# A change to a kernel

A Trainium2 kernel in raw Bass. Each change is traced through the code before it is run; then its result is given, and at the end why.

## The inputs

From the reference program:

~~~python
D_MODEL = 1024
BATCH = 1
SEQ = 512
DEPTH = 1
CHUNK = 64
HEAD_DIM = 64
A_HEADS = 4
IDX_HEADS = 4
IDX_DIM = 64
TOPK_MAX = 256
A_QBLOCK = 64
B_HEADS = 4
B_PREV_CHUNKS = 8
B_REL_PAST = 256
B_REL_FUTURE = CHUNK - 1
B_REL_SIZE = B_REL_PAST + B_REL_FUTURE + 1
C_HEADS = 4
C_KV_HEADS = 2
WINDOW = 128
C_PREV_CHUNKS = WINDOW // CHUNK - 1
D_HEADS = 4
SB_QBLOCK = 128
T5_BUCKETS = 32
T5_MAX_DIST = 128
T5_HEADS = A_HEADS + C_HEADS
N_BRANCH = 4
BRANCH_WIDTH = 4 * HEAD_DIM
D_FF = -(-(8 * D_MODEL) // (3 * 256)) * 256
ALPHA = (2 * DEPTH) ** 0.25
BETA = (8 * DEPTH) ** -0.25
LN_EPS = 1e-5
NEG_INF = -1e30
IN_WIDTH = sum(IN_SIZES)
kernel_name = 'hybrid_chunk_streaming_block'
_drawn_inputs = setup_inputs
def setup_inputs(seed: int = 0) -> dict:
    key = jax.random.key(seed)
    ks = jax.random.split(key, 14)
    def nrm(k, shape, scale):
        return jax.random.normal(k, shape, jnp.float32) * scale
    return {
        'x': nrm(ks[0], (BATCH, SEQ, D_MODEL), 1.0),
        'w_in': nrm(ks[1], (DEPTH, D_MODEL, IN_WIDTH), D_MODEL ** -0.5),
        'rel_bias_b': nrm(ks[2], (DEPTH, B_REL_SIZE, B_HEADS), 0.5),
        'sinks_c': nrm(ks[3], (DEPTH, C_HEADS), 1.0),
        'w_branch': nrm(ks[4], (DEPTH, N_BRANCH, BRANCH_WIDTH, D_MODEL), BETA * BRANCH_WIDTH ** -0.5),
        'w_out': nrm(ks[5], (DEPTH, D_MODEL, D_MODEL), BETA * D_MODEL ** -0.5),
        'ln_mix_g': 1.0 + nrm(ks[6], (DEPTH, D_MODEL), 0.02),
        'ln_mix_b': nrm(ks[7], (DEPTH, D_MODEL), 0.02),
        'w_ffn_in': nrm(ks[8], (DEPTH, D_MODEL, 2 * D_FF), D_MODEL ** -0.5),
        'w_ffn_out': nrm(ks[9], (DEPTH, D_FF, D_MODEL), BETA * D_FF ** -0.5),
        'ln_ffn_g': 1.0 + nrm(ks[10], (DEPTH, D_MODEL), 0.02),
        'ln_ffn_b': nrm(ks[11], (DEPTH, D_MODEL), 0.02),
        't5_table': nrm(ks[12], (T5_BUCKETS, T5_HEADS), 0.5),
    }
def setup_inputs(seed=0):
    import zlib
    import numpy as np
    out = dict(_drawn_inputs(seed))
    spreads = {}
    factors = {'rel_bias_b': 5.977,
     'sinks_c': 22.656,
     'ln_mix_b': 2.751,
     'ln_ffn_g': 8.556,
     'ln_ffn_b': 8.278,
     't5_table': 3.354}
    for name, (base, spread) in spreads.items():
        noise = np.random.default_rng([zlib.crc32(name.encode()), seed]).standard_normal(out[name].shape)
        drawn = base * np.exp(spread * noise) if base else spread * noise
        out[name] = jnp.asarray(drawn.astype(out[name].dtype))
    for name, factor in factors.items():
        out[name] = (out[name] * factor).astype(out[name].dtype)
    return out
~~~

## The kernel

This version passes the check below. Parts that the changes do not touch are left out, as marked.

~~~python
from contextlib import ExitStack
import concourse.bass as bass
from concourse import mybir
SEQ, D_MODEL = 512, 1024
P = 128
HEAD = 64
HEADS = 4
D_FF = 2816
ALPHA = 2.0 ** 0.25
LN_EPS = 1e-5
TOPK = 128
NEG = -1e30
# ... lines 13 to 18 left out
KT = D_MODEL // P
TOK = SEQ // P
CHUNK_COLS = 2048
CW = CHUNK_COLS // KT
FT = D_FF // P
PAIRS = D_FF // CW
# ... lines 25 to 37 left out
PIECES = [(k, k + 1) for k in range(KT - 2)] + [(KT - 2, KT)]
VALUE_PIECES = [(0, 1), (1, 2), (2, 4), (4, KT)]
VALUES_AT = {k: i for i, (k, _) in enumerate(VALUE_PIECES)}
OUT0 = N_SLOTS
# ... lines 42 to 47 stand in the diff
         + [("A", h, s) for h, s in enumerate((24, 25, 26, 29))])
UNIT_AT = {s: n for n, (kind, _, s) in enumerate(UNITS) if kind != "I"}
ROUNDS = {5: 7, 6: 2, 7: 6, 8: 1, 9: 6, 10: 1, 11: 6, 13: 1, 14: 1, 15: 2, 16: 2, 17: 1, 18: 2, 19: 3, 20: 3, 21: 3,
          22: 1}
assert sum(ROUNDS.values()) == 3 * (TOPK // 8)
MASK_SLOT = 22
HALF = [slice(0, SEQ // 2), slice(SEQ // 2, SEQ)]
# ... lines 55 to 82 left out
    return sum(banks_of(k) for k, _, _ in UNITS[:n])
def stage2_banks_before(n):
    return sum(banks_of(k) for k, _, _ in UNITS[:n] if k != "I")
# ... lines 86 to 106 left out
    return next(i for i, (_, w) in enumerate(SLOTS) if w == what)
def layer_program(nc, stream, xT, x, t5T, relR, sinks, g1c, b1c, g1, b1, g2, b2, out):
    f32, f32r, bf16 = mybir.dt.float32, mybir.dt.float32r, mybir.dt.bfloat16
    ACT, ALU, AX = mybir.ActivationFunctionType, mybir.AluOpType, mybir.AxisListType
    K = 1024
    base = -(-nc.sbuf_base // 32) * 32
    def at(name, offset, shape, dt):
        return nc.alloc_sbuf_tensor_at(name, shape, dt, offset=base + int(offset))
    x_hi = at("x_hi", 0, [P, KT, SEQ], f32r)
    x_lo = at("x_lo", 16 * K, [P, KT, SEQ], f32r)
    raw = at("raw", 32 * K, [P, 2, CHUNK_COLS], f32)
    w_all = at("w_all", 48 * K, [P, 6, CHUNK_COLS], f32r)
    w_hi, w_lo = w_all[:, 0:2], w_all[:, 2:4]
    R = 80 * K
# ... lines 121 to 123 left out
    def parts_of(c):
        return (early_hi, early_lo) if home(c) is None else (w_hi[:, home(c)], w_lo[:, home(c)])
# ... lines 126 to 138 left out
    pT_hi = at("pT_hi", R + 78 * K, [P, 1280], f32r)
    pT_lo, v_odd, o_sum = {}, {}, {}
    for kinds, first, summed in (("D", R + 88 * K, R + 95 * K), ("B", R + 28 * K, R + 46 * K), ("CA", R + 61 * K, R + 46 * K)):
        for kind in kinds:
            pT_lo[kind] = at(f"pT_lo_{kind}", first, [P, 1280], f32r)
            v_odd[kind] = at(f"v_stack_{kind}1", first + 5 * K, [P, TOK, P], f32r)
            o_sum[kind] = at(f"o_sum_{kind}", summed, [P, SEQ], f32)
    sel = at("sel", R + 83 * K, [P, 1280], f32)
    y_hi = at("y_hi", R + 38 * K, [P, KT, SEQ], f32r)
# ... lines 148 to 153 stand in the diff
    o_hi = at("o_hi", R + 104 * K, [P, 2, 2, SEQ], f32r)
    o_lo = at("o_lo", R + 112 * K, [P, 2, 2, SEQ], f32r)
    vec_t5 = at("vec_t5", R + 104 * K, [2 * HEADS, 640], f32)
    vec_rel = at("vec_rel", R + 107 * K, [HEADS, 640], f32)
    t5_sb = at("t5_sb", R + 110 * K, [2 * HEADS, 32], f32)
    rel_sb = at("rel_sb", R + 111 * K, [HEADS, REL_PAST + REL_FUTURE + 1], f32)
# ... lines 160 to 165 stand in the diff
    ident = at("ident", M, [P, P], f32)
    ident_bf = at("ident_bf", M + 512, [P, P], bf16)
    not_causal = at("not_causal", M + 768, [P, P], bf16)
# ... lines 169 to 172 left out
    for kinds, even_first, odd in (("ID", R + 36 * K, R + 98 * K), ("B", R + 36 * K, R + 22 * K),
                                   ("CA", R + 8 * K, R + 10 * K)):
        for kind in kinds:
# ... lines 176 to 205 left out
    log_var = tiny("log_var", 13, [P, TOK])
    part_mean = tiny("part_mean", 14, [P, 1])
    offset = tiny("offset", 15, [P, 2])
# ... lines 209 to 214 stand in the diff
        banks = [ctx.enter_context(nc.psum_tensor(f"bank{i}", [P, 512], f32)) for i in range(8)]
        prod, score, obank = banks[0:4], banks[4:7], banks[7]
        def sem(name):
            return ctx.enter_context(nc.semaphore(name))
        raw_loaded = [sem("raw_loaded_even"), sem("raw_loaded_odd")]
# ... lines 220 to 234 left out
        hi_ready, lo_ready = sem("hi_ready"), sem("lo_ready")
        out_chunk_done, ffn_chunk_done, merged = sem("out_chunk_done"), sem("ffn_chunk_done"), sem("merged")
# ... lines 237 to 251 left out
        x1_hi_ready, x1_lo_ready, x1_scaled = sem("x1_hi_ready"), sem("x1_lo_ready"), sem("x1_scaled")
        gate_done, up_done = sem("gate_done"), sem("up_done")
        tanh_ready, gated, hidden_ready, h_hi_ready, h_lo_ready = (
            sem("tanh_ready"), sem("gated"), sem("hidden_ready"), sem("h_hi_ready"), sem("h_lo_ready"))
        ffn_done, out_ready, norm_half_ready = sem("ffn_done"), sem("out_ready"), sem("norm_half_ready")
        gain_ready, fin_half_ready = sem("gain_ready"), sem("fin_half_ready")
        end_hi_ready, end_lo_ready = sem("end_hi_ready"), sem("end_lo_ready")
# ... lines 259 to 264 stand in the diff
            if kind == "C":
                return t[:, h % 2], t[:, 2], HEAD * (h // 2)
            if kind == "I":
                return t[:, h // 2], t[:, 2], HEAD * (h % 2)
            return t[:, h // 2], t[:, 2 + h // 2], HEAD * (h % 2)
        def stack_rows(kind, h):
            row = head_rows(kind, h)[2]
            return slice(row, row + HEAD), slice(HEAD - row, 2 * HEAD - row)
# ... lines 273 to 278 left out
            return v_odd[UNITS[n][0]] if n % 2 else v_even
        def bias_keys(kind, h, width):
            return bias[kind][:, h, 0:width][:, ::-1]
# ... lines 282 to 291 stand in the diff
            if c < OUT0:
                eng.wait_ge(tile_done, TILE0[c + 1])
            elif c < FIN0 - 1:
                eng.wait_ge(out_chunk_done, c - OUT0 + 1)
            elif c == FIN0 - 1:
                eng.wait_ge(mix_done, 2 * TOK)
            elif c < FOUT0:
                eng.wait_ge((gate_done, up_done)[(c - FIN0) % 2], 2 * ((c - FIN0) // 2 + 1))
            else:
                eng.wait_ge(ffn_chunk_done, c - FOUT0 + 1)
        def load_values(eng, i):
            k, end = VALUE_PIECES[i]
            eng.dma_start(by_tile(raw, 0)[:, k:end, 0:CVW],
                          stream[0].rearrange("p (k n) -> p k n", k=KT)[:, k:end, 0:CVW]).then_inc(values_loaded[i], 16)
        def values_of(w, i):
            k, end = VALUE_PIECES[i]
            return by_tile(w, 0)[:, k:end, 0:P]
        def third_piece(w, i):
            k, end = VALUE_PIECES[i]
            return w[:, CW * k:CW * end]
        @block.sync
        def _(sp):
            def load_third(i):
                done = third_loaded[i] if i < len(third_loaded) else raw_loaded[0]
                sp.dma_start(third_piece(early_raw, i), third_piece(stream[2], i)).then_inc(done, 16)
            sp.dma_start(xraw[:, 0:1, :], xT[:, 0:1, :]).then_inc(x_loaded[0], 16)
            for i, (k, end) in enumerate(PIECES):
                s = slice(CW * k, CW * end)
                if i and k in VALUES_AT:
                    load_values(sp, VALUES_AT[k])
                sp.dma_start(raw[:, 1, s], stream[1, :, s]).then_inc(first_loaded[i], 16)
                if i:
                    sp.dma_start(xraw[:, k:end, :], xT[:, k:end, :]).then_inc(x_loaded[i], 16)
                if k in VALUES_AT:
# ... lines 326 to 335 stand in the diff
            sp.wait_ge(out_ready, TOK)
            sp.dma_start(out[P * (TOK - 1):, 0:512], result[:, TOK - 1, 0:512]).then_inc(stored, 16)
            sp.wait_ge(out_ready, TOK + 2)
            sp.dma_start(out[P * (TOK - 1):, 768:], result[:, TOK - 1, 768:]).then_inc(stored, 16)
            sp.wait_ge(stored, 16 * (TOK + 2))
        @block.gpsimd
        def _(pool):
            steps = [0]
            def step(ins):
                steps[0] += 1
                ins.then_inc(pool_step, 1)
            def step_wait():
                pool.wait_ge(pool_step, steps[0])
# ... lines 349 to 353 left out
            step_wait()
# ... lines 355 to 367 left out
            lo = -(SEQ - 1)
            for a, b, bucket in t5_ranges(lo, P):
                first, end = VL - (b - lo), VL - (a - lo)
# ... lines 371 to 378 left out
            step_wait()
# ... lines 380 to 382 left out
            for tile, row, width in ((bias["B"], 2 * HEADS, 512), (bias["C"], HEADS, 256), (bias["A"], 0, 512)):
                first = vec_dram.offset + row * VL + 1
                pool.dma_start(tile[:], bass.AP(vec_dram.tensor, first, [[1, P], [VL, HEADS], [1, width]])).then_inc(bias_loaded, 16)
# ... lines 386 to 392 left out
            pool.dma_start(resid[:], x.rearrange("(t p) n -> p t n", p=P)).then_inc(resid_loaded, 16)
            wait_used(pool, N_SLOTS - 1)
            pool.dma_start(ln_g[:], bass.AP(g1.tensor, g1.offset, [[0, P], [1, D_MODEL]])).then_inc(ln1_loaded, 16)
            pool.dma_start(ln_b[:], bass.AP(b1.tensor, b1.offset, [[0, P], [1, D_MODEL]])).then_inc(ln1_loaded, 16)
            pool.wait_ge(ln1_loaded, 32)
            def root(tok):
                pool.wait_ge(squares_ready, tok + 1)
                pool.tensor_scalar(var_eps[:, tok:tok + 1], squares[:, tok:tok + 1], 1.0 / D_MODEL, LN_EPS, ALU.mult,
                                   ALU.add).then_inc(var_ready, 1)
                pool.wait_ge(var_ready, tok + 1)
# ... lines 403 to 413 stand in the diff
            def step(ins):
                steps[0] += 1
                ins.then_inc(act_step, 1)
            def step_wait():
                act.wait_ge(act_step, steps[0])
            def high(c):
                s = c % 2
                act.wait_ge(raw_loaded[s], 16 * (c // 2))
                wait_used(act, {PAIR + 1: 2, PAIR + 2: PAIR - 1}.get(c, c - 2))
                act.activation(parts_of(c)[0], raw[:, s, :], ACT.Copy).then_inc(hi_ready, 1)
            def empty_tile(c, j):
# ... lines 425 to 428 left out
                if kind == "G":
                    branch, quarter = what
                    if what == SLOTS[-1][1]:
                        act.activation(probs[:, 512 * j:512 * (j + 1)], src[:], ACT.Tanh, scale=0.5).then_inc(act_emptied, 1)
# ... lines 433 to 553 left out
            for i, (k, end) in enumerate(PIECES):
# ... lines 555 to 564 left out
                copy = act.activation(w_hi[:, 1, s], raw[:, 1, s], ACT.Copy)
# ... lines 566 to 632 left out
            def norm(tok, width=D_MODEL):
                act.wait_ge(rstd_ready, tok + 1)
                v = resid[:, tok, 0:width]
                act.activation(v, v, ACT.Identity, scale=rstd[:, tok:tok + 1], bias=shift[:, tok:tok + 1]).then_inc(norm_ready, 1)
# ... lines 637 to 642 left out
            def x1_high(half, first, end):
                for k in range(first, end):
                    act.wait_ge(x1t_ready, KT * half + k + 1)
                    act.activation(x_hi[:, k, HALF[half]], x1t[:, k, HALF[half]], ACT.Copy).then_inc(x1_hi_ready, 1)
# ... lines 647 to 652 left out
            high(FIN0)
# ... lines 654 to 656 left out
            high(FIN0 + 1)
            norm(3, D_MODEL // 2)
            def high_of(c, s, loads, used, count):
# ... lines 660 to 666 stand in the diff
                    high_of(FIN0 + 1 + 2 * p, (FIN0 + 1) % 2, p + (FIN0 + 1) // 2, up_done, 2 * p)
                for j in range(2):
                    act.wait_ge(gate_done, 2 * p + (j + 1))
# ... lines 670 to 689 stand in the diff
                step_wait()
                act.activation(rstd[:, one], log_var[:, one], ACT.Exp, scale=-0.5).then_inc(root_ready, 1)
            act.wait_ge(consts_ready, 1)
# ... lines 693 to 714 left out
        def _(dve):
            steps = [0]
            def step(ins):
                steps[0] += 1
                ins.then_inc(dve_step, 1)
            def step_wait():
                dve.wait_ge(dve_step, steps[0])
            def low(c, s=None):
                hi, lo = parts_of(c) if s is None else (w_hi[:, 1 - s], w_lo[:, 1 - s])
                s = c % 2 if s is None else s
                dve.wait_ge(hi_ready, c)
                dve.tensor_tensor(lo, raw[:, s, :], hi.bitcast(f32), ALU.subtract).then_inc(lo_ready, 1)
# ... lines 727 to 760 left out
            def index_unit(n):
                h = UNITS[n][1]
                dve.wait_ge(cvw_ready, 1)
                for b, r in enumerate((3, 2, 1)):
# ... lines 765 to 770 left out
                    else:
                        dve.wait_ge(index_used, 3 * (h - 1) + b + 1)
                        ins = dve.scalar_tensor_tensor(sel[:, s], probs[:, s], weight, sel[:, s], ALU.mult, ALU.add)
                    ins.then_inc(index_used, 1)
                if h == HEADS - 1:
                    dve.wait_ge(index_used, 3 * HEADS)
                    for b, r in enumerate((3, 2, 1)):
                        end = b * 512 + P * (r + 1)
# ... lines 779 to 881 left out
            for i, (k, end) in enumerate(PIECES):
# ... lines 883 to 901 left out
                part = dve.tensor_tensor(w_lo[:, 1, s], raw[:, 1, s], w_hi[:, 1, s].bitcast(f32), ALU.subtract)
# ... lines 903 to 911 left out
            for t in range(1, N_SLOTS):
# ... lines 913 to 980 left out
                if t == MASK_SLOT:
                    for b, r in enumerate((3, 2, 1)):
                        s = slice(b * 512, b * 512 + P * (r + 1))
                        last = dve.tensor_scalar(sel[:, s], sel[:, s], TAKEN / 2, NEG * UNSCALE, ALU.is_gt, ALU.mult)
                    step(last)
                    step_wait()
            for k in range(EARLY):
                y_low(k)
            for k in range(EARLY, KT):
                late_gate(k)
# ... lines 991 to 1001 stand in the diff
                                  ALU.add, ALU.mult).then_inc(mean_ready, 1)
            def refine(n, tok):
                one = slice(tok, tok + 1)
                if n:
                    if tok == TOK - 1:
                        dve.wait_ge(rest_var_ready, 2)
                        step(dve.tensor_tensor(var_eps[:, one], rest_var[:], offset[:, 0:1], ALU.subtract))
# ... lines 1009 to 1011 left out
                    step_wait()
                dve.wait_ge(root_ready, TOK * n + tok + 1)
                step(dve.scalar_tensor_tensor(newton[:, one], rstd[:, one], var_eps[:, one], rstd[:, one], ALU.mult, ALU.mult))
                step_wait()
                if n:
                    dve.scalar_tensor_tensor(rstd[:, one], newton[:, one], -3.0, rstd[:, one], ALU.add,
                                             ALU.mult).then_inc(rstd_ready, 1)
                    return
                step(dve.tensor_scalar(newton[:, one], newton[:, one], -0.5, 1.5, ALU.mult, ALU.add))
                step_wait()
                step(dve.tensor_tensor(rstd[:, one], rstd[:, one], newton[:, one], ALU.mult))
                step_wait()
                dve.tensor_tensor(shift[:, one], neg_mean[:, one], rstd[:, one], ALU.mult).then_inc(rstd_ready, 1)
            dve.wait_ge(resid_loaded, 16)
            def x1_turned(half):
                for k in range(KT):
                    dve.wait_ge(turned, 4 * half + k // 2 + 1)
                    first = SEQ // 2 * (k % 2)
                    dve.tensor_scalar(x1t[:, k, HALF[half]], banks[4 * half + k // 2][:, first:first + SEQ // 2], g1_col[:, k:k + 1],
                                      b1_col[:, k:k + 1], ALU.mult, ALU.add).then_inc(x1t_ready, 1)
            def x1_low(half, first, end):
                for k in range(first, end):
                    dve.wait_ge(x1_hi_ready, KT * half + k + 1)
                    dve.tensor_tensor(x_lo[:, k, HALF[half]], x1t[:, k, HALF[half]], x_hi[:, k, HALF[half]].bitcast(f32),
                                      ALU.subtract).then_inc(x1_lo_ready, 1)
# ... lines 1037 to 1046 left out
            dve.wait_ge(hi_ready, FIN0)
            for half in range(2):
                if half:
                    row_means(mix_done, 3)
                s = slice(CHUNK_COLS // 2 * half, CHUNK_COLS // 2 * (half + 1))
                dve.tensor_tensor(w_lo[:, 1 - fin, s], raw[:, fin, s], w_hi[:, 1 - fin, s].bitcast(f32),
                                  ALU.subtract).then_inc(lo_ready if half else fin_half_ready, 1)
            x1_low(0, KT // 2, KT)
            refine(0, TOK - 1)
# ... lines 1056 to 1062 stand in the diff
                    x1_low(1, 0, KT)
                for j in range(2):
# ... lines 1065 to 1070 stand in the diff
                        scale_rows(tok)
                for j in range(2):
                    dve.wait_ge(up_done, 2 * p + (j + 1))
# ... lines 1074 to 1079 stand in the diff
                                      h_hi[:, bass.ds(2 * p + j, 1), :].bitcast(f32), ALU.subtract).then_inc(h_lo_ready, 1)
            def scale_rows(tok):
                if tok == 0:
                    dve.wait_ge(turned, KT)
                    dve.wait_ge(ln1_loaded, 32)
                step(dve.tensor_tensor(resid[:, tok, :], resid[:, tok, :], ln_g[:], ALU.mult))
# ... lines 1086 to 1098 stand in the diff
                                              ALU.add, ALU.mult))
            def finish(tok, s=slice(0, D_MODEL)):
                dve.wait_ge(rstd_ready, TOK + tok + 1)
                step_wait()
                dve.scalar_tensor_tensor(result[:, tok, s], result[:, tok, s], rstd[:, tok:tok + 1], ln_b[:, s],
                                         ALU.mult, ALU.add).then_inc(out_ready, 1)
# ... lines 1105 to 1117 stand in the diff
            last = slice(TOK - 1, TOK)
            step(end_sum(0))
            step_wait()
            dve.tensor_scalar(part_mean[:], sums[:, 0, last], -2.0 / D_MODEL, None, ALU.mult).then_inc(part_mean_ready, 1)
# ... lines 1122 to 1124 left out
            dve.tensor_scalar(neg_mean[:, last], sums[:, 0, last], sums[:, 1, last], -1.0 / D_MODEL,
                              ALU.add, ALU.mult).then_inc(mean_ready, 1)
            dve.wait_ge(mean_ready, 2 * TOK)
            dve.wait_ge(part_squares_ready, 1)
            dve.tensor_scalar(offset[:, 1:2], part_squares[:, 0:1], 1.0 / D_MODEL, LN_EPS, ALU.mult, ALU.add).then_inc(part_var_ready, 1)
# ... lines 1130 to 1134 left out
        def _(pe):
            PARTS = ((0, 0), (0, 1), (1, 0))
# ... lines 1137 to 1156 left out
            def first_chunks():
                tiles = ([columns(0, 0, P, CW)] + [columns(1, P * j, P, CW) for j in range(2)]
                         + [columns(None, P * j, P, CW) for j in range(2)])
                homes = [*prod, score[2]]
# ... lines 1161 to 1249 left out
            def unit_scores(n):
# ... lines 1251 to 1263 left out
                for tiles in order:
                    for r in tiles:
                        b, col, k0, width = score_place(kind, r)
# ... lines 1267 to 1277 left out
            def unit_stage2(n):
# ... lines 1279 to 1284 left out
                for bank_keys in order:
                    for kb in bank_keys:
                        b, col, q0, width = key_place(kind, kb)
                        for r in range(q0 // P, (q0 + width) // P):
                            pb, pcol, k0, _ = score_place(kind, r)
                            p0 = pb * 512 + pcol + P * kb - k0
                            c0 = col + P * r - q0
# ... lines 1292 to 1336 left out
            def turn(half):
# ... lines 1338 to 1348 left out
            def last_chunks_by_tokens(tile, c0, n_chunks, chunk_signal, done, left_ready):
                pe.wait_ge(lo_ready, c0 + n_chunks - 2)
                pe.wait_ge(left_ready, 2 * n_chunks)
                for tok in range(TOK):
# ... lines 1353 to 1356 left out
                    if tok == TOK - 1:
                        ins.then_inc(chunk_signal, 1)
                    order = [(half, kk) for half in range(2) for kk in range(2)]
                    if tok == 0:
                        order = [(half, kk) for kk in range(2) for half in range(2)]
                    for half, kk in order:
                        if tok == 0 and half == 0:
                            pe.wait_ge(end_lo_ready, kk + 1)
                        for n in range(len(PARTS)):
# ... lines 1366 to 1383 stand in the diff
                                    ins = tile(j, tok, kk, n, half)
                    ins.then_inc(chunk_signal, 1)
                if before_last is None:
                    last_chunks_by_tokens(tile, c0, n_chunks, chunk_signal, done, left_ready)
                    return
                for j, tok in [(0, 0), (0, 1), (1, 0), (1, 1), (0, 2), (1, 2), (0, 3), (1, 3)]:
                    j += n_chunks - 2
                    if tok == 0:
                        pe.wait_ge(lo_ready, c0 + j)
                        pe.wait_ge(left_ready, 2 * j + 2)
                    if j == n_chunks - 2 and tok == TOK - 1:
                        before_last()
                    for half in range(2):
                        for kk in range(2):
                            for n in range(len(PARTS)):
                                ins = tile(j, tok, kk, n, half)
                        if j == n_chunks - 1:
                            ins.then_inc(done, 1)
                    if j == n_chunks - 2 and tok == TOK - 1:
                        ins.then_inc(chunk_signal, 1)
            pe.wait_ge(dve_emptied, EMPTIED_BY.count("dve"))
            pe.wait_ge(probsT_ready, stage2_banks_before(len(UNITS)))
            pe.wait_ge(o_lo_ready, HEADS * len(BRANCH_ORDER))
            rows_product(OUT0, KT // 2, (y_hi, y_lo), out_chunk_done, mix_done, y_lo_ready,
                         lambda: pe.wait_ge(act_emptied, EMPTIED_BY.count("act")), lambda: turn(0))
            def x1_tiles(which, half, tiles=(0, 1)):
                w = [columns(home(FIN0 + which), P * j, P, CW) for j in range(2)]
                early, late = range(KT // 2), range(KT // 2, KT)
                steps = ([(0, 0, k) for k in range(KT)] + [(0, 1, k) for k in early] + [(1, 0, k) for k in range(KT)]
                         + [(0, 1, k) for k in late])
                for n, (a, b, k) in enumerate(steps):
                    pe.wait_ge(x1_lo_ready if b else x1_hi_ready, KT * half + k + 1)
                    if n == 0:
                        pe.wait_ge(hi_ready, FIN0 + which)
                    if n == KT + KT // 2:
                        if which == 0 and half == 0:
                            pe.wait_ge(fin_half_ready, 1)
                        else:
                            pe.wait_ge(lo_ready, FIN0 + which)
                    if n == 2 * KT and which == 0 and half == 0:
                        pe.wait_ge(lo_ready, FIN0)
                    for j in tiles:
                        if n == 0 and half == 0:
                            pe.wait_ge(x1t_ready, 2 * (2 * which + j + 1))
                        ins = pe.matmul(banks[2 * which + j][:, HALF[half]], w[j][a](k), (x_hi, x_lo)[b][:, k, HALF[half]],
# ... lines 1429 to 1435 stand in the diff
                    x1_tiles(1, 0, (0,))
                    x1_tiles(0, 1)
                    x1_tiles(1, 1, (0,))
                    products(banks[3][:], columns(home(FIN0 + 1), P, P, CW), x_all, range(KT)).then_inc(up_done, 1)
                    return
                for which, signal, freed in ((0, gate_done, gated), (1, up_done, hidden_ready)):
                    pe.wait_ge(lo_ready, 2 * p + (FIN0 + which))
                    for j in range(2):
                        if not early:
                            pe.wait_ge(freed, 2 * p + (j - 3))
# ... lines 1446 to 1454 stand in the diff
def kernel(**inputs):
    import numpy as np
    import concourse.bacc as bacc
# ... lines 1458 to 1461 left out
    every = slice(None)
# ... lines 1463 to 1466 left out
    stream = np.zeros((N_CHUNKS, P, CHUNK_COLS), np.float32)
    for c, (kind, what) in enumerate(SLOTS):
# ... lines 1469 to 1507 left out
~~~

## The check

Each version is built for the chip and then run in the instruction-level simulator with its race detector on. The run must end, and the outputs must be finite and agree with the reference within bounds. A version can fail by a data race, a semaphore race, a deadlock, NaN or inf, wrong values, a read of memory that it has not written, or a refusal by the build. The simulator fills memory that was never written with NaN and refuses most reads of bytes that still belong to an earlier tile.

## Change 1, to the kernel above

~~~diff
--- before.py
+++ after.py
@@ -42,6 +42,14 @@
 FIN0 = OUT0 + 4
 FOUT0 = FIN0 + 2 * PAIRS
 N_CHUNKS = FOUT0 + FT // 2
+BLOCKED = 8
+N_LOADS = N_CHUNKS + BLOCKED
+PLAIN0 = FOUT0 + 2 * BLOCKED
+FIRST_PASS = ((2, 1, (4, 5)), (1, 0, (6, 7)), (0, 3, (0, 1)), (3, 2, (2, 3)))
+SECOND_PASS = ((0, 0, (4, 5)), (2, 2, (6, 7)), (1, 1, (0, 1)))
+ADDS = ((0, 0, 0, 1, True), (1, 0, 0, 1, False), (1, 1, 1, 1, True), (2, 0, 0, 1, False), (2, 1, 0, 1, True),
+        (3, 0, 0, -1, False), (3, 0, 1, 1, True),
+        (4, 1, 0, 1, False), (4, 1, 1, -1, False), (5, 0, 1, 1, False), (5, 1, 1, 1, False), (6, 1, 1, 1, False))
 INDEX_SLOT = 3
 UNITS = ([("I", h, INDEX_SLOT + h // 2) for h in range(4)] + [("D", h, 6 + 2 * h) for h in range(4)]
          + [("B", h, 13 + h) for h in range(4)] + [("C", h, 18 + i) for i, h in enumerate((0, 2, 1, 3))]
@@ -148,6 +156,14 @@
     y_lo = at("y_lo", R + 54 * K, [P, KT, SEQ], f32r)
     h_hi = at("h_hi", R, [P, FT, SEQ], f32r)
     h_lo = at("h_lo", R + 44 * K, [P, FT, SEQ], f32r)
+    h_hi4, h_lo4 = [h[:].rearrange("p t (b n) -> p (t b) n", b=2) for h in (h_hi, h_lo)]
+    mixed = at("mixed", R + 80 * K, [P, 5, 256], f32)
+    g_hi = at("g_hi", R + 85 * K, [P, 3, 256], f32r)
+    g_lo = at("g_lo", R + 116 * K, [P, 3, 256], f32r)
+    g_back = at("g_back", 0, [P, 5, 2, 3, 256], f32r)
+    spare = at("spare", R + 112 * K, [P, CHUNK_COLS], f32)
+    kept = [at(f"kept{i}", R + 4 * K * j + 44 * K * lo, [P, 2, 512], f32)
+            for i, (j, lo) in enumerate(((3, 0), (3, 1), (4, 0), (4, 1), (5, 0), (5, 1), (6, 0)))]
     xraw = at("xraw", R + 88 * K, [P, KT, SEQ], f32)
     gates = at("gates", R + 88 * K, [P, KT, SEQ], f32)
     resid = at("resid", R + 88 * K, [P, TOK, D_MODEL], f32)
@@ -160,6 +176,7 @@
     ln_g = at("ln_g", R + 104 * K, [P, D_MODEL], f32)
     ln_b = at("ln_b", R + 108 * K, [P, D_MODEL], f32)
     swi = at("swi", R + 112 * K, [P, 2, SEQ], f32)
+    swi4 = swi[:].rearrange("p t (b n) -> p (t b) n", b=2)
     result = at("result", 32 * K, [P, TOK, D_MODEL], f32)
     x1t = at("x1t", R + 72 * K, [P, KT, SEQ], f32)
     M = R + 120 * K
@@ -209,6 +226,7 @@
     part_squares = tiny("part_squares", 16, [P, 2])
     rest_var = tiny("rest_var", 17, [P, 1])
     VL = SEQ + P
+    g_dram = nc.dram_tensor("second_pass_lefts", (2 * BLOCKED, P, 3, 256), f32r, kind="Internal").ap()
     vec_dram = nc.dram_tensor("bias_vectors", (3 * HEADS, VL), f32, kind="Internal").ap()
     ctx = ExitStack()
     with ctx:
@@ -259,6 +277,10 @@
         part_mean_ready, end_sum_ready = sem("part_mean_ready"), sem("end_sum_ready")
         part_squares_ready, rest_var_ready = sem("part_squares_ready"), sem("rest_var_ready")
         part_var_ready = sem("part_var_ready")
+        spare_loaded, sums_ready = sem("spare_loaded"), sem("sums_ready")
+        mixed_ready, g_hi_ready, g_lo_ready, g_stored = sem("mixed_ready"), sem("g_hi_ready"), sem("g_lo_ready"), sem("g_stored")
+        g_loaded = [sem(f"g_loaded{j}") for j in range(BLOCKED)]
+        part_done, part_taken = sem("part_done"), sem("part_taken")
         block = ctx.enter_context(nc.Block())
         def head_rows(kind, h):
             t = qk[kind]
@@ -282,10 +304,24 @@
         def ffn_pairs(eng, pair):
             pair(0, 0, first=True, early=True)
             pair(1, 1, early=True)
-            with eng.Fori(2, PAIRS - 1, 2) as p:
+            with eng.Fori(2, BLOCKED, 2) as p:
                 pair(p, 0)
                 pair(p + 1, 1)
-            pair(PAIRS - 1, 0)
+            for p in range(BLOCKED, PAIRS):
+                pair(p, p % 2, plain=True)
+        def raw_of(q):
+            if q < 2:
+                return raw[:, 1 - q], raw_loaded[1 - q], 16 * ((FOUT0 + q) // 2)
+            i, turn = (1, 0, 2)[(q - 2) % 3], (q - 2) // 3
+            if i == 2:
+                return spare, spare_loaded, 16 * (turn + 1)
+            return raw[:, i], raw_loaded[i], 16 * ((FOUT0 + 1 - i) // 2 + turn + 1)
+        def width_of(q):
+            return 1536 if BLOCKED <= q < 2 * BLOCKED else CHUNK_COLS
+        def g_parts(j):
+            if j < 5:
+                return g_back[:, j, 0], g_back[:, j, 1]
+            return h_hi4[:, 4 * (j - 5):4 * (j - 5) + 3, :], h_lo4[:, 4 * (j - 5):4 * (j - 5) + 3, :]
         def by_tile(w, s):
             return w[:, s, :].rearrange("p (k n) -> p k n", k=KT)
         def wait_used(eng, c):
@@ -326,10 +362,17 @@
                     load_third(VALUES_AT[k])
             sp.wait_ge(lo_ready, 1)
             sp.dma_start(raw[:, 1, :], stream[3]).then_inc(raw_loaded[1], 16)
-            with sp.Fori(4, N_CHUNKS - 1, 2) as c:
+            with sp.Fori(4, FOUT0 + 1, 2) as c:
                 for j in range(2):
                     sp.wait_ge(lo_ready, c - 2 + j)
                     sp.dma_start(raw[:, j, :], stream[bass.ds(c + j, 1)].rearrange("a p n -> p (a n)")).then_inc(raw_loaded[j], 16)
+            for q in range(1, N_LOADS - FOUT0):
+                place, loaded, _ = raw_of(q)
+                if q == 4:
+                    sp.wait_ge(h_lo_ready, FT)
+                else:
+                    sp.wait_ge(lo_ready, FOUT0 + q - (2 if q < 4 else 3))
+                sp.dma_start(place[:], stream[FOUT0 + q - (BLOCKED if q >= BLOCKED else 0)]).then_inc(loaded, 16)
             for tok in range(TOK - 1):
                 sp.wait_ge(out_ready, tok + 1)
                 sp.dma_start(out[tok * P:(tok + 1) * P, :], result[:, tok, :]).then_inc(stored, 16)
@@ -403,11 +446,25 @@
                 pool.tensor_tensor(rstd[:, tok:tok + 1], var_eps[:, tok:tok + 1], minus_half[:], ALU.pow).then_inc(root_ready, 1)
             for tok in range(TOK):
                 root(tok)
+            def store_lefts(p):
+                pool.wait_ge(g_lo_ready, p + 1)
+                for i, part in enumerate((g_hi, g_lo)):
+                    pool.dma_start(g_dram[2 * p + i], part[:]).then_inc(g_stored, 16)
+            store_lefts(0)
             pool.wait_ge(x1_scaled, TOK)
             pool.dma_start(ln_g[:], bass.AP(g2.tensor, g2.offset, [[0, P], [1, D_MODEL]])).then_inc(ln2_loaded, 16)
             pool.dma_start(ln_b[:], bass.AP(b2.tensor, b2.offset, [[0, P], [1, D_MODEL]])).then_inc(ln2_loaded, 16)
             pool.wait_ge(ln2_loaded, 32)
             pool.tensor_scalar(ln_g[:], ln_g[:], -0.5, 1.0, ALU.mult, ALU.mult).then_inc(gain_ready, 1)
+            for p in range(1, BLOCKED):
+                store_lefts(p)
+            pool.wait_ge(g_stored, 32 * BLOCKED)
+            pool.wait_ge(up_done, FT)
+            for j in range(BLOCKED):
+                if j >= 5:
+                    pool.wait_ge(ffn_chunk_done, j - 4)
+                for i, part in enumerate(g_parts(j)):
+                    pool.dma_start(part, g_dram[2 * j + i]).then_inc(g_loaded[j], 16)
         @block.scalar
         def _(act):
             steps = [0]
@@ -660,7 +717,7 @@
                 act.wait_ge(raw_loaded[s], loads * 16)
                 act.wait_ge(used, count)
                 act.activation(w_hi[:, 1 - s, :], raw[:, s, :], ACT.Copy).then_inc(hi_ready, 1)
-            def ffn_pair(p, parity, first=False, early=False):
+            def ffn_pair(p, parity, first=False, early=False, plain=False):
                 if first:
                     x1_high(1, 0, KT)
                 else:
@@ -670,20 +727,52 @@
                     if not first:
                         act.wait_ge(h_lo_ready, 2 * p + (j - 1))
                     act.activation(swi[:, j, :], banks[4 * parity + j][:], ACT.Tanh, scale=0.5).then_inc(tanh_ready, 1)
+                if plain and p == PAIRS - 1:
+                    act.wait_ge(sums_ready, 1)
                 high_of(FIN0 + 2 + 2 * p, FIN0 % 2, p + (FIN0 + 2) // 2, gate_done, 2 * p + 2)
+                if not plain:
+                    act.wait_ge(hidden_ready, 2 * p + 2)
+                    act.wait_ge(mixed_ready, p + 1)
+                    act.activation(h_hi4[:, bass.ds(4 * p, 3), :], mixed[:, 0:3, :], ACT.Copy)
+                    act.activation(h_hi4[:, bass.ds(4 * p + 3, 1), :], swi4[:, 3:4, :], ACT.Copy).then_inc(h_hi_ready, 2)
+                    if not first:
+                        act.wait_ge(g_stored, 32 * p)
+                    act.activation(g_hi[:, 0:2, :], mixed[:, 3:5, :], ACT.Copy)
+                    act.activation(g_hi[:, 2:3, :], swi4[:, 0:1, :], ACT.Copy).then_inc(g_hi_ready, 1)
+                    return
                 for j in range(2):
                     act.wait_ge(hidden_ready, 2 * p + (j + 1))
                     act.activation(h_hi[:, bass.ds(2 * p + j, 1), :], swi[:, j:j + 1, :], ACT.Copy).then_inc(h_hi_ready, 1)
             ffn_pairs(act, ffn_pair)
             act.preload_act_table_set("natural_log_exp_and_others")
-            for c in range(FOUT0, N_CHUNKS - 2):
-                high(c + 1)
-            end = (N_CHUNKS - 1) % 2
-            act.wait_ge(raw_loaded[end], 16 * ((N_CHUNKS - 1) // 2))
-            wait_used(act, N_CHUNKS - 3)
+            def take(first, homes):
+                for i, pair in enumerate(homes):
+                    if i < len(homes) - 1:
+                        act.wait_ge(part_done, first + i + 1 - (first > 0))
+                    else:
+                        act.wait_ge(ffn_chunk_done, BLOCKED * (1 + (first > 0)))
+                    for a in range(2):
+                        copy = act.activation(kept[first + i][:, a, :], banks[pair[a]][:], ACT.Copy)
+                    copy.then_inc(part_taken, 1)
+            for q in range(1, N_LOADS - FOUT0 - 1):
+                place, loaded, count = raw_of(q)
+                if q < 2 * BLOCKED:
+                    act.wait_ge(sums_ready, q + 1)
+                else:
+                    act.wait_ge(loaded, count)
+                wait_used(act, FOUT0 + q - 2)
+                s = slice(0, width_of(q))
+                act.activation(parts_of(FOUT0 + q)[0][:, s], place[:, s], ACT.Copy).then_inc(hi_ready, 1)
+                if q == BLOCKED:
+                    take(0, [pair for _, _, pair in FIRST_PASS])
+                if q == 2 * BLOCKED:
+                    take(len(FIRST_PASS), [pair for _, _, pair in SECOND_PASS])
+            place, loaded, count = raw_of(N_LOADS - 1 - FOUT0)
+            act.wait_ge(loaded, count)
+            wait_used(act, N_LOADS - 3)
             for kk in range(2):
                 s = slice(D_MODEL * kk, D_MODEL * (kk + 1))
-                act.activation(w_hi[:, 1 - end, s], raw[:, end, s], ACT.Copy).then_inc(end_hi_ready, 1)
+                act.activation(parts_of(N_LOADS - 1)[0][:, s], place[:, s], ACT.Copy).then_inc(end_hi_ready, 1)
             def root(tok, value, scale, bias):
                 one = slice(tok, tok + 1)
                 step(act.activation(log_var[:, one], value, ACT.Ln, scale=scale, bias=bias))
@@ -991,11 +1080,11 @@
                 y_low(k)
             for c in range(OUT0, FIN0 - 1):
                 low(c + 1)
-            def row_means(done, tok):
+            def row_means(done, tok, scale=ALPHA):
                 for half in range(2):
                     dve.wait_ge(done, 2 * tok + half + 1)
                     v = resid[:, tok, 512 * half:512 * (half + 1)]
-                    step(dve.scalar_tensor_tensor(v, v, ALPHA, banks[2 * tok + half][:], ALU.mult, ALU.add,
+                    step(dve.scalar_tensor_tensor(v, v, scale, banks[2 * tok + half][:], ALU.mult, ALU.add,
                                                   accum_out=sums[:, half, tok:tok + 1]))
                 step_wait()
                 dve.tensor_scalar(neg_mean[:, tok:tok + 1], sums[:, 0, tok:tok + 1], sums[:, 1, tok:tok + 1], -1.0 / D_MODEL,
@@ -1056,7 +1145,21 @@
             dve.wait_ge(rstd_ready, TOK)
             v = resid[:, TOK - 1, D_MODEL // 2:]
             dve.tensor_scalar(v, v, rstd[:, TOK - 1:TOK], shift[:, TOK - 1:TOK], ALU.mult, ALU.add).then_inc(norm_half_ready, 1)
-            def ffn_pair(p, parity, first=False, early=False):
+            def block_sums(q):
+                place, loaded, count = raw_of(q)
+                w11, w12, w21, w22 = [place[:, 512 * i:512 * (i + 1)] for i in range(4)]
+                dve.wait_ge(loaded, count)
+                if q < BLOCKED:
+                    step(dve.tensor_tensor(w12, w11, w22, ALU.add))
+                    step_wait()
+                    step(dve.tensor_tensor(w11, w21, w11, ALU.subtract))
+                    step_wait()
+                    dve.tensor_tensor(w21, w21, w22, ALU.add).then_inc(sums_ready, 1)
+                else:
+                    step(dve.tensor_tensor(w21, w12, w22, ALU.subtract))
+                    step_wait()
+                    dve.tensor_tensor(w12, w11, w12, ALU.add).then_inc(sums_ready, 1)
+            def ffn_pair(p, parity, first=False, early=False, plain=False):
                 low(2 * p + (FIN0 + 1), (FIN0 + 1) % 2)
                 if first:
                     x1_turned(1)
@@ -1065,6 +1168,8 @@
                     dve.wait_ge(tanh_ready, 2 * p + (j + 1))
                     dve.scalar_tensor_tensor(swi[:, j, :], swi[:, j, :], 1.0, banks[4 * parity + j][:], ALU.add,
                                              ALU.mult).then_inc(gated, 1)
+                if plain and p == PAIRS - 1:
+                    block_sums(0)
                 low(2 * p + (FIN0 + 2), FIN0 % 2)
                 if early:
                     for tok in (2 * p, 2 * p + 1):
@@ -1074,6 +1179,25 @@
                     dve.wait_ge(gated, 2 * p + (j + 1))
                     dve.scalar_tensor_tensor(swi[:, j, :], swi[:, j, :], 0.5, banks[4 * parity + 2 + j][:], ALU.mult,
                                              ALU.mult).then_inc(hidden_ready, 1)
+                if not plain:
+                    dve.wait_ge(hidden_ready, 2 * p + 2)
+                    e1, e2, o1, o2 = [swi4[:, i:i + 1, :] for i in range(4)]
+                    dve.tensor_tensor(mixed[:, 0:1, :], e1, o2, ALU.add)
+                    dve.tensor_tensor(mixed[:, 1:2, :], o1, o2, ALU.subtract)
+                    dve.tensor_tensor(mixed[:, 2:4, :], swi4[:, 0:2, :], swi4[:, 2:4, :], ALU.add)
+                    dve.tensor_tensor(mixed[:, 4:5, :], e2, e1, ALU.subtract).then_inc(mixed_ready, 1)
+                    dve.wait_ge(mixed_ready, p + 1)
+                    dve.wait_ge(g_hi_ready, p + 1)
+                    dve.tensor_tensor(g_lo[:, 0:2, :], mixed[:, 3:5, :], g_hi[:, 0:2, :].bitcast(f32), ALU.subtract)
+                    dve.tensor_tensor(g_lo[:, 2:3, :], e1, g_hi[:, 2:3, :].bitcast(f32), ALU.subtract).then_inc(g_lo_ready, 1)
+                    dve.wait_ge(h_hi_ready, 2 * p + 2)
+                    dve.tensor_tensor(h_lo4[:, bass.ds(4 * p, 3), :], mixed[:, 0:3, :],
+                                      h_hi4[:, bass.ds(4 * p, 3), :].bitcast(f32), ALU.subtract)
+                    dve.tensor_tensor(h_lo4[:, bass.ds(4 * p + 3, 1), :], o2,
+                                      h_hi4[:, bass.ds(4 * p + 3, 1), :].bitcast(f32), ALU.subtract).then_inc(h_lo_ready, 2)
+                    return
+                if p == BLOCKED:
+                    dve.wait_ge(g_stored, 32 * BLOCKED)
                 for j in range(2):
                     dve.wait_ge(h_hi_ready, 2 * p + (j + 1))
                     dve.tensor_tensor(h_lo[:, bass.ds(2 * p + j, 1), :], swi[:, j:j + 1, :],
@@ -1086,13 +1210,35 @@
                 step_wait()
                 dve.tensor_tensor(resid[:, tok, :], resid[:, tok, :], ln_b[:], ALU.add).then_inc(x1_scaled, 1)
             ffn_pairs(dve, ffn_pair)
-            for c in range(FOUT0, N_CHUNKS - 2):
-                low(c + 1)
-            end = (N_CHUNKS - 1) % 2
+            def add_part(n):
+                part, i, j, sign, first = ADDS[n]
+                v = resid[:, 2 * i:2 * i + 2, 512 * j:512 * (j + 1)]
+                dve.wait_ge(part_taken, part + 1)
+                step_wait()
+                if first:
+                    step(dve.scalar_tensor_tensor(v, v, ALPHA, kept[part][:], ALU.mult, ALU.add))
+                else:
+                    step(dve.tensor_tensor(v, v, kept[part][:], ALU.add if sign > 0 else ALU.subtract))
+            block_sums(1)
+            dve.wait_ge(x1_scaled, TOK)
+            for q in range(1, N_LOADS - FOUT0 - 1):
+                if q + 1 < 2 * BLOCKED:
+                    block_sums(q + 1)
+                hi, lo = parts_of(FOUT0 + q)
+                s = slice(0, width_of(q))
+                dve.wait_ge(hi_ready, FOUT0 + q)
+                dve.tensor_tensor(lo[:, s], raw_of(q)[0][:, s], hi[:, s].bitcast(f32), ALU.subtract).then_inc(lo_ready, 1)
+                if BLOCKED < q < 2 * BLOCKED:
+                    add_part(q - BLOCKED - 1)
+            for n in range(BLOCKED - 1, len(ADDS)):
+                add_part(n)
+            place = raw_of(N_LOADS - 1 - FOUT0)[0]
+            hi, lo = parts_of(N_LOADS - 1)
             for kk in range(2):
                 s = slice(D_MODEL * kk, D_MODEL * (kk + 1))
                 dve.wait_ge(end_hi_ready, kk + 1)
-                dve.tensor_tensor(w_lo[:, 1 - end, s], raw[:, end, s], w_hi[:, 1 - end, s].bitcast(f32), ALU.subtract).then_inc(end_lo_ready, 1)
+                dve.tensor_tensor(lo[:, s], place[:, s], hi[:, s].bitcast(f32), ALU.subtract).then_inc(end_lo_ready, 1)
+            step_wait()
             def center(tok, s=slice(0, D_MODEL)):
                 dve.wait_ge(mean_ready, TOK + tok + 1)
                 step(dve.scalar_tensor_tensor(result[:, tok, s], resid[:, tok, s], neg_mean[:, tok:tok + 1], ln_g[:, s],
@@ -1105,13 +1251,13 @@
             def end_sum(half):
                 dve.wait_ge(ffn_done, 2 * (TOK - 1) + half + 1)
                 v = resid[:, TOK - 1, 512 * half:512 * (half + 1)]
-                return dve.scalar_tensor_tensor(v, v, ALPHA, banks[2 * (TOK - 1) + half][:], ALU.mult, ALU.add,
+                return dve.scalar_tensor_tensor(v, v, 1.0, banks[2 * (TOK - 1) + half][:], ALU.mult, ALU.add,
                                                 accum_out=sums[:, half, TOK - 1:TOK])
             dve.wait_ge(x1_scaled, TOK)
             dve.wait_ge(gain_ready, 1)
             dve.wait_ge(end_lo_ready, 2)
             for tok in range(TOK - 1):
-                row_means(ffn_done, tok)
+                row_means(ffn_done, tok, 1.0)
                 center(tok)
                 refine(1, tok)
                 finish(tok)
@@ -1366,18 +1512,20 @@
                             ins = tile(n_chunks - 1, tok, kk, n, half)
                         if kk:
                             ins.then_inc(done, 1)
-            def rows_product(c0, n_chunks, left, chunk_signal, done, left_ready, first_banks_free, before_last=None):
+            def rows_product(c0, n_chunks, left, chunk_signal, done, left_ready, first_banks_free, before_last=None, k0=0):
                 def tile(j, tok, kk, n, half):
                     (a, b), k, first = PARTS[n], 2 * j + kk, D_MODEL * kk + 512 * half
-                    return pe.matmul(banks[2 * tok + half][:], left[a][:, k, P * tok:P * (tok + 1)],
+                    return pe.matmul(banks[2 * tok + half][:], left[a][:, k0 + k, P * tok:P * (tok + 1)],
                                      parts_of(c0 + j)[b][:, first:first + 512], start=k == 0 and n == 0,
                                      stop=k == 2 * n_chunks - 1 and n == len(PARTS) - 1)
                 for j in range(n_chunks - 2):
                     pe.wait_ge(lo_ready, c0 + j)
                     for kk in range(2):
                         pe.wait_ge(left_ready, 2 * j + kk + 1)
-                        for tok in (2, 3, 0, 1):
-                            if j == 0 and kk == 0 and tok == 0:
+                        for tok in (1, 2, 3, 0) if k0 else (2, 3, 0, 1):
+                            if k0 and j == 0 and kk == 0 and tok != 1:
+                                pe.wait_ge(part_taken, len(FIRST_PASS) + {2: 1, 3: 2, 0: 3}[tok])
+                            if not k0 and j == 0 and kk == 0 and tok == 0:
                                 first_banks_free()
                             for n in range(len(PARTS)):
                                 for half in range(2):
@@ -1429,7 +1577,7 @@
                                         start=n == 0, stop=n == len(steps) - 1)
                         if half and n == len(steps) - 1:
                             ins.then_inc((gate_done, up_done)[which], 1)
-            def ffn_pair(p, parity, first=False, early=False):
+            def ffn_pair(p, parity, first=False, early=False, plain=False):
                 if first:
                     x1_tiles(0, 0)
                     turn(1)
@@ -1446,9 +1594,34 @@
                         products(banks[4 * parity + 2 * which + j][:], columns(home(FIN0 + which), P * j, P, CW), x_all,
                                  range(KT)).then_inc(signal, 1)
             ffn_pairs(pe, ffn_pair)
+            def blocked_pass(second):
+                for j in range(BLOCKED):
+                    c = FOUT0 + BLOCKED * second + j
+                    pe.wait_ge(lo_ready, c)
+                    if second:
+                        pe.wait_ge(g_loaded[j], 32)
+                        lefts, first_left = g_parts(j), 0
+                    else:
+                        lefts, first_left = (h_hi4, h_lo4), 4 * j
+                    for i, (block, left, homes) in enumerate(SECOND_PASS if second else FIRST_PASS):
+                        if j == 0 and second:
+                            pe.wait_ge(part_taken, i + 1)
+                        if j == 0 and not second and i == 2:
+                            pe.wait_ge(hidden_ready, FT)
+                        for tok in range(2):
+                            for n, (a, b) in enumerate(PARTS):
+                                ins = pe.matmul(banks[homes[tok]][:], lefts[a][:, first_left + left, P * tok:P * (tok + 1)],
+                                                parts_of(c)[b][:, 512 * block:512 * (block + 1)], start=j == 0 and n == 0,
+                                                stop=j == BLOCKED - 1 and n == len(PARTS) - 1)
+                        if j == BLOCKED - 1 and i < len(SECOND_PASS if second else FIRST_PASS) - 1:
+                            ins.then_inc(part_done, 1)
+                    ins.then_inc(ffn_chunk_done, 1)
             pe.wait_ge(hidden_ready, FT - 2)
-            rows_product(FOUT0, FT // 2, (h_hi, h_lo), ffn_chunk_done, ffn_done, h_lo_ready,
-                         lambda: pe.wait_ge(hidden_ready, FT))
+            pe.wait_ge(h_lo_ready, 2 * BLOCKED)
+            blocked_pass(False)
+            blocked_pass(True)
+            pe.wait_ge(h_lo_ready, FT)
+            rows_product(PLAIN0, FT // 2 - BLOCKED, (h_hi, h_lo), ffn_chunk_done, ffn_done, h_lo_ready, None, k0=2 * BLOCKED)
 def _chunk(w, rows, cols):
     part = w[rows, cols]
     return part.reshape(part.shape[0] // P, P, part.shape[1]).transpose(1, 0, 2)
~~~

### Trace

1. The hunks in order.
- Constants: `BLOCKED = 8`, `N_LOADS`, `PLAIN0`, the two pass tables and `ADDS`.
- SBUF: aliases `h_hi4`, `h_lo4`, `swi4`, and new `mixed`, `g_hi`, `g_lo`, `g_back`, `spare`, `kept`. DRAM: `g_dram`.
- Semaphores: sixteen new ones.
- `ffn_pairs`: pairs 0-7 mixed, 8-10 plain. Helpers `raw_of`, `width_of`, `g_parts`.
- SP: FOUT loads rotate over raw 1, raw 0 and spare, with chunks 0-7 loaded twice.
- Pool: stores the g parts and reloads them.
- ACT: mixed splits, `take`, and new high loops.
- DVE: `block_sums`, the mixes, `add_part`, and the row-sum scale changed to 1.0.
- PE: `blocked_pass` twice, then `rows_product` with `k0=16` over three chunks.

2. Algebra. Write e1, o1, e2, o2 for A11, A12, A21, A22. `mixed` is [e1+o2, o1-o2, e1+o1, e2+o2, e2-e1]. `h_hi4` holds lefts e1+o2, o1-o2, e1+o1, o2. g holds e2+o2, e2-e1, e1. First-pass `block_sums` gives block 1 = w11+w22, block 0 = w21-w11, block 2 = w21+w22, block 3 = w22. `FIRST_PASS` is therefore M7, M1, M4, M5. The second load gives block 2 = w12-w22, block 1 = w11+w12, block 0 = w11, so `SECOND_PASS` is M2, M3, M6. `width_of` = 1536 covers blocks 0-2.

3. `ADDS`: C11 = M7+M1+M4-M5, C22 = M1-M2+M3+M6, C21 = M4+M2, C12 = M5+M3. These are Strassen's formulas. Each quadrant has exactly one `first=True`, so ALPHA applies once, and later sums use 1.0. The count is 12: n=0..6 at q=9..15, then `range(7, 12)`. Values are right.

4. Raw rotation. `raw_of(0)` is raw 1, so FOUT0 must be odd. FIN0 is then odd and `FIN0 % 2` = 1 in `high_of` agrees. The SP Fori ends at c=FOUT0-1 and loads through FOUT0. q=1 goes to raw 0 after lo_ready FOUT0-1, q=2 to raw 1 after FOUT0, q=3 to raw 0 after FOUT0+1, q=5 to raw 1 after FOUT0+2 (q=2's consumer). The last are q=16 spare, q=17 raw 1, q=18 raw 0. For q=2 the count is 16*(FOUT0//2+1), one above chunk FOUT0's. Each semaphore has one load in flight, because the next waits for the last one's low.

5. Could `spare` (R+112..120K) hit live `swi` or `g_lo`? q=4 waits `h_lo_ready, FT`. The counts are 8 pairs of 2 plus 6 of 1, which is 22. DVE waited `g_stored, 32 * BLOCKED` at p=8 before those last increments, so the g_lo stores have landed. Closed.

6. `mixed` R+80..85K and `g_hi` R+85..88K lie in x1t (R+72..88K) and in h_lo tiles 18-21. In pair 0, DVE runs `x1_low(1, 0, KT)` before mixing, and that waited for every `x1_hi_ready`. ACT's g_hi write waits `mixed_ready`. At the far end, h_lo tile 18 is written at p=9, after the p=8 `g_stored` wait. M starts at R+120K, where spare ends.

7. Reuse per pair, p=3. ACT waits `g_stored, 96`, which store 2 completes, and that store waited `g_lo_ready, 3`. So g_hi is free from both DVE and DMA. DVE's g_lo write waits `g_hi_ready, 4`, hence also behind 96. Store 3 cannot be issued before then, so no mixed count meets the wait. Overwriting `mixed` in pair 4 follows DVE's waits on `g_hi_ready` and `h_hi_ready`. The tanh into swi waits `h_lo_ready` 2p-1 and 2p; the prior pair has brought it to 2p.

8. Several mixes carry one increment on the last. The Trainium skill's PSUM page says the ScalarE and VectorE queues are strict FIFO, and that engine-attached updates fire on completion. The printed MASK_SLOT loop likewise steps only its last instruction before reading back, but that shows only that the checker accepts the form. DVE reads back only after `mixed_ready`, which the last mix signals.

9. Is `.then_inc(h_hi_ready, 2)` legal? The Trainium skill's overview says compute semaphores increment by 1. No other printed compute increment uses 2. Whether the builder refuses it cannot be told from printed lines. Arithmetic is consistent either way that it is accepted. This stays as residual risk.

10. Pool order. `store_lefts(0)` comes before `x1_scaled, TOK`. x1_scaled reaches 4 in DVE pair 1 before mixing. ACT pair 1 needs `g_stored` 32, met by store 0. There is no cycle. `g_back` takes 30 KiB at offset 0, over x_hi and x_lo. The pool waits `up_done, FT`, after every matmul that reads them. All g_dram reads follow `g_stored` 256. The Trainium skill's DMA page says an f32r destination always casts and that casts need GpSimd; pool issues these.

11. g reloads j=5..7 land in pairs 0..2 of h_hi and h_lo after `ffn_chunk_done` 1, 2, 3, that is after chunks 0, 1, 2. `kept` uses pairs 3-6, 4 KiB each, disjoint from those and from plain tiles 16-21 (R+32K up). Its first write follows `part_done` 1, raised at j=7, when pairs 3 and 4 are no longer read. kept[4..6] in pairs 5 and 6 wait `part_done` 4, 5 and `ffn_chunk_done` 16.

12. Banks. First pass: (4,5) and (6,7) follow hidden_ready 20 (pair 9, parity 1). (0,1) and (2,3) wait `hidden_ready, FT` at i=2. Second pass on (4,5), (6,7), (0,1) waits part_taken 1, 2, 3, each matching its kept part. Plain phase: tok 2 waits 5, tok 3 waits 6, tok 0 waits 7.

13. Tok 1 (banks 2,3) has no part_taken wait, though kept[3] reads them. Is that a race? `pe.wait_ge(lo_ready, PLAIN0)` needs ACT's q=16 copy, issued after `take(0, ...)` at q=8 on a FIFO engine. So kept[3] was copied. Closed.

14. Deadlock at q=8. ACT copies chunk 8, then waits ffn_chunk_done 8, which needs low(7). DVE at q=7 runs `block_sums(8)` first, whose load waits only lo_ready FOUT0+5. low(7) follows, and PE finishes. DVE at q=8 needs load 9, gated by low 6. At q=9 `add_part(0)` needs part_taken 1 from `take`. At q=16 ACT's second take waits chunk count 16, which needs low 15 and g_loaded 7, both free. q=17 needs used count 16, and the last chunk needs 17, raised by the plain j=0 chunk.

15. `block_sums(0)` runs in pair 10 before `low(FOUT0)`, and ACT waits sums_ready 1 there. Later copies up to q=15 wait q+1. In-place steps have `step_wait` between dependent ones. Increment steps appear in no Fori body: the loop's pairs 2-7 are neither early nor plain.

16. End. `result` covers raw. DVE's lows and `end_lo_ready, 2` precede it, and the added `step_wait()` orders the adds before `row_means`. Last-chunk lefts use `k0 + k` = 20, 21. `home` is left out; old code used slot 1-c%2 in this stage, and parity still alternates through q=18.

17. Weighing. No certain fault is found. The riskiest access is tok 1's overwrite of banks 2 and 3, closed by `pe.wait_ge(lo_ready, c0 + j)` through ACT's order. Doubt remains on the increment by 2 and on unseen helper lines. The forecast is a pass.

Verdict before the run: it passes the check (chance of passing: 78 in 100).

### Result

The version passed the check. It also gave the right result on a Trainium2 chip.

## Why change 1 passed

A near version read memory that it had not written, or went out of bounds:

~~~text
RuntimeError: Attempt to read data for sbuf tensor swi4_112 (id: 69) accessed memory that's potentially conflicting with
  - swi_111 (line 122, 
~~~

From that version to this one:

~~~diff
--- before.py
+++ after.py
@@ -157,6 +157,5 @@
     h_hi = at("h_hi", R, [P, FT, SEQ], f32r)
     h_lo = at("h_lo", R + 44 * K, [P, FT, SEQ], f32r)
-    h_hi4 = at("h_hi4", R, [P, 2 * FT, 256], f32r)
-    h_lo4 = at("h_lo4", R + 44 * K, [P, 2 * FT, 256], f32r)
+    h_hi4, h_lo4 = [h[:].rearrange("p t (b n) -> p (t b) n", b=2) for h in (h_hi, h_lo)]
     mixed = at("mixed", R + 80 * K, [P, 5, 256], f32)
     g_hi = at("g_hi", R + 85 * K, [P, 3, 256], f32r)
@@ -178,5 +177,5 @@
     ln_b = at("ln_b", R + 108 * K, [P, D_MODEL], f32)
     swi = at("swi", R + 112 * K, [P, 2, SEQ], f32)
-    swi4 = at("swi4", R + 112 * K, [P, 4, 256], f32)
+    swi4 = swi[:].rearrange("p t (b n) -> p (t b) n", b=2)
     result = at("result", 32 * K, [P, TOK, D_MODEL], f32)
     x1t = at("x1t", R + 72 * K, [P, KT, SEQ], f32)
~~~

The place most easily broken is the quarter-wise view of the hidden tile. In every mixed pair DVE writes the product with `scalar_tensor_tensor(swi[:, j, :], ...)`, signalling `hidden_ready`. DVE then reads the same bytes as e1, e2, o1, o2, and ACT reads `swi4[:, 3:4, :]` and `swi4[:, 0:1, :]`. `swi4 = swi[:].rearrange("p t (b n) -> p (t b) n", b=2)` makes these reads accesses to the tensor that was written.

The near version allocated `swi4` with its own `at("swi4", R + 112 * K, ...)`. The address and size are the same, 4 KiB, but nothing ever writes under that name. The message says so: the read for `swi4_112` meets bytes belonging to `swi_111`. The message and the check's own rule on bytes of an earlier tile decide the case: in most reads, bytes must be read under the tensor that wrote them.

The same edit turned `h_hi4` and `h_lo4` into views. The message does not mention them.

The new bytes also hold. Bank pair (2, 3), for example, has no `part_taken` wait before the plain product. It is covered by `pe.wait_ge(lo_ready, c0 + j)`, since that chunk's ACT copy is issued after `take(0, ...)`.

The trace in hindsight. The forecast was right. Steps 7, 11, 12 and 13 close the real ordering risks: mixed buffers, reloads, kept parts and banks.

Step 9 is false: "No other printed compute increment uses 2". The change also prints `.then_inc(h_lo_ready, 2)` on DVE, so there are two such increments. The pass settles its doubt: the builder accepts both, and the chip's result was right.

The trace listed `swi4` as an alias in step 1 but never tested under which name its bytes were written. The near version's fault was therefore left unexamined.

Step 16 rested on the left-out `home`, with a parity guess from old code. The passing run shows no fault there.

To carry over. When a change reads an existing SBUF buffer in a new shape, check that the new name is a view of the tensor that was written, not a second allocation at the same offset.
